# A change to a kernel

A Trainium2 kernel in raw Bass. Each change is traced through the code before it is run; then its result is given, and at the end why.

## The inputs

From the reference program:

~~~python
D_MODEL = 1024
BATCH = 1
SEQ = 256
DEPTH = 2
ROPE_THETA = 500000.0
NORM_EPS = 1e-6
QBLOCK = 128
N_BRANCH = 3
MLA_HEADS = 8
MLA_NOPE = 64
MLA_ROPE = 32
MLA_V = 64
MLA_Q_RANK = 384
MLA_KV_RANK = 256
HEAD_DIM = 64
PARTIAL_ROT_DIM = HEAD_DIM // 4
DIL_CONFIGS = ((128, 1), (512, 4), (2048, 16))
DIL_GROUPS = len(DIL_CONFIGS)
DIL_HEADS = 6
DIFF_HEADS = 4
D_FF = 2816
CONV_WIDTH = 3
GATE_COLS = N_BRANCH * D_MODEL
MLA_COLS = MLA_Q_RANK + MLA_KV_RANK + MLA_ROPE
DIL_COLS = DIL_GROUPS * 3 * DIL_HEADS * HEAD_DIM
DIFF_COLS = 3 * DIFF_HEADS * 2 * HEAD_DIM
IN_COLS = GATE_COLS + MLA_COLS + DIL_COLS + DIFF_COLS
SPLITS = [GATE_COLS, GATE_COLS + MLA_COLS, GATE_COLS + MLA_COLS + DIL_COLS]
MLA_OUT = MLA_HEADS * MLA_V
DIL_OUT = DIL_HEADS * HEAD_DIM
DIFF_OUT = DIFF_HEADS * 2 * HEAD_DIM
kernel_name = 'hybrid_mla_dilated_diff_encoder'
_drawn_inputs = setup_inputs
def setup_inputs(seed: int = 0) -> dict:
    key = jax.random.key(seed)
    ks = jax.random.split(key, 24)
    f32 = jnp.float32
    def nrm(k, shape, scale):
        return jax.random.normal(k, shape, f32) * scale
    def gain(k, n):
        return 1.0 + 0.02 * jax.random.normal(k, (DEPTH, n), f32)
    x = jax.random.normal(ks[0], (BATCH, SEQ, D_MODEL), f32)
    positions = jnp.arange(SEQ, dtype=jnp.int32)[None, :] + jax.random.randint(ks[1], (BATCH, 1), 0, 1024, dtype=jnp.int32)
    return {
        'x': x,
        'positions': positions,
        'attn_pre_norm': gain(ks[2], D_MODEL),
        'w_in': nrm(ks[3], (DEPTH, D_MODEL, IN_COLS), D_MODEL ** -0.5),
        'mla_q_norm': gain(ks[4], MLA_Q_RANK),
        'mla_w_uq': nrm(ks[5], (DEPTH, MLA_Q_RANK, MLA_HEADS * (MLA_NOPE + MLA_ROPE)), MLA_Q_RANK ** -0.5),
        'mla_kv_norm': gain(ks[6], MLA_KV_RANK),
        'mla_w_ukv': nrm(ks[7], (DEPTH, MLA_KV_RANK, MLA_HEADS * (MLA_NOPE + MLA_V)), MLA_KV_RANK ** -0.5),
        'diff_lambda': nrm(ks[8], (DEPTH, 4, HEAD_DIM), 0.1),
        'diff_subln': gain(ks[9], 2 * HEAD_DIM),
        'w_branch_mla': nrm(ks[10], (DEPTH, MLA_OUT, D_MODEL), MLA_OUT ** -0.5),
        'w_branch_dil': nrm(ks[11], (DEPTH, DIL_OUT, D_MODEL), DIL_OUT ** -0.5),
        'w_branch_diff': nrm(ks[12], (DEPTH, DIFF_OUT, D_MODEL), DIFF_OUT ** -0.5),
        'w_out': nrm(ks[13], (DEPTH, D_MODEL, D_MODEL), D_MODEL ** -0.5),
        'attn_post_norm': gain(ks[14], D_MODEL),
        'ffn_pre_norm': gain(ks[15], D_MODEL),
        'w_up': nrm(ks[16], (DEPTH, D_MODEL, 2 * D_FF), D_MODEL ** -0.5),
        'ffn_conv': nrm(ks[17], (DEPTH, CONV_WIDTH, 2 * D_FF), CONV_WIDTH ** -0.5),
        'w_down': nrm(ks[18], (DEPTH, D_FF, D_MODEL), D_FF ** -0.5),
        'ffn_post_norm': gain(ks[19], D_MODEL),
    }
def setup_inputs(seed=0):
    import zlib
    import numpy as np
    out = dict(_drawn_inputs(seed))
    spreads = {}
    factors = {'mla_q_norm': 8.0,
     'mla_kv_norm': 8.0,
     'ffn_post_norm': 3.623,
     'diff_lambda': 3.863,
     'diff_subln': 8.0}
    for name, (base, spread) in spreads.items():
        noise = np.random.default_rng([zlib.crc32(name.encode()), seed]).standard_normal(out[name].shape)
        drawn = base * np.exp(spread * noise) if base else spread * noise
        out[name] = __import__('jax').numpy.asarray(drawn.astype(out[name].dtype))
    for name, factor in factors.items():
        out[name] = (out[name] * factor).astype(out[name].dtype)
    return out
~~~

## The kernel

This version passes the check below. Parts that the changes do not touch are left out, as marked.

~~~python
from contextlib import ExitStack
import math
import numpy as np
import concourse.bass as bass
from concourse import mybir
F32 = mybir.dt.float32
F32R = mybir.dt.float32r
BF16 = mybir.dt.bfloat16
I32 = mybir.dt.int32
ALU = mybir.AluOpType
ACT = mybir.ActivationFunctionType
AX = mybir.AxisListType
P = 128
D = 1024
SEQ = 256
DEPTH = 2
NT = SEQ // P
KD = D // P
EPS = 1e-6
MLA_H, NOPE, ROPE, MLA_V = 8, 64, 32, 64
QK_M = NOPE + ROPE
# ... lines 22 to 25 left out
D_FF = 2816
FT = D_FF // P
MLA0 = 3 * D
DIL0 = MLA0 + MLA_COLS
DIFF0 = DIL0 + DIL_G * 3 * DIL_H * HD
MLA_SCALE = float(QK_M) ** -0.5
SCALE = float(HD) ** -0.5
MASKED = -(2.0 ** 100)
# ... lines 34 to 40 stand in the diff
NU = D_FF // 256
def plan_pieces():
    pieces = []
    for c in range(2):
        pieces += [("mla", c, k, 4, 336) for k in (0, 4)]
    pieces += [("diff", 0, k, 4, 512) for k in (0, 4)]
    pieces += [("diff", 1, 0, 4, 512), ("uq", 0, 0, 3, 384), ("diff", 1, 4, 4, 512), ("uq", 1, 0, 3, 384)]
    pieces += [("diff", 2, 0, 4, 512), ("ukv", 0, 0, 2, 512), ("diff", 2, 4, 4, 512), ("ukv", 1, 0, 2, 512)]
# ... lines 49 to 63 left out
PIECES = plan_pieces()
NPIECE = len(PIECES)
OUT0 = PIECES.index(("out", 0, 0, 4, 512))
UP0 = PIECES.index(("up", 0, 0, 8, 256))
# ... lines 68 to 70 left out
def staged_by(n):
    kind, c, k0, nk, _ = PIECES[n]
    if kind in ("uq", "ukv") or (k0 + nk == 8 and ((kind == "diff" and c < 2) or (kind == "dil" and c % 3 < 2))):
# ... lines 74 to 78 left out
def plan_steps():
# ... lines 80 to 129 left out
    s.append(("tp", 26))
    w()
    s.append(("tp", 27))
    w()
    s.append(("pv", 10))
    while n < PIECES.index(("out", 0, 0, 4, 512)):
        w()
# ... lines 137 to 143 stand in the diff
    return s
STEPS = plan_steps()
T_ORDER = [x for x in STEPS if x[0] in ("tq", "tp", "td")]
T_OF = {x: n for n, x in enumerate(T_ORDER)}
# ... lines 148 to 150 left out
def plan_tiles():
    tiles, first = [], {}
    for n, (kind, c, k0, nk, cols) in enumerate(PIECES):
# ... lines 154 to 157 left out
        first[n] = len(tiles)
# ... lines 159 to 162 left out
TILES, FIRST_TILE = plan_tiles()
NTILE = len(TILES)
assert NTILE % NB == 0
BY_DVE = ("bmla", "bdiff", "bdil", "out", "down")
# ... lines 167 to 174 left out
def completing_piece(m):
    kind, c = TILES[m][0:2]
    return max(n for n, x in enumerate(PIECES) if x[0] == kind and (kind == "down" or x[1] == c))
DONE_ORDER = sorted(range(NTILE), key=lambda m: (completing_piece(m), m))
def full_count(m):
    return sum(1 for x in DONE_ORDER[:DONE_ORDER.index(m) + 1] if x not in GROUP_END)
def emptied(n):
    who = "dve" if TILES[n][0] in BY_DVE else "act"
    if TILES[n][0] in ("out", "down"):
# ... lines 184 to 189 stand in the diff
          if kind in ("uq", "ukv") or (kind == "diff" and c < 2) or (kind == "dil" and c % 3 < 2)]
STAGE_OF = {n: s for s, n in enumerate(STAGED)}
# ... lines 192 to 200 stand in the diff
    out, rest = [], 2 * math.pi
    for _ in range(3):
        e = math.floor(math.log2(rest))
        q = 2.0 ** (e - 7)
        c = math.floor(rest / q) * q
        out.append(c)
# ... lines 207 to 210 left out
def build_trunk(nc, a, out):
    with ExitStack() as ctx:
        def sb(name, shape, dt=F32, scope=ctx):
            return scope.enter_context(nc.sbuf_tensor(name, shape, dt))
        def sem(name):
            return ctx.enter_context(nc.semaphore(name))
        sb("pad_512", [P, 96])
        x = sb("x_rows", [P, NT, D])
        hT_hi = sb("hT_hi", [P, KD, SEQ], F32R)
        hT_lo = sb("hT_lo", [P, KD, SEQ], F32R)
# ... lines 221 to 223 left out
        post_gain = sb("post_gain", [P, D])
        ident = sb("ident", [P, P])
# ... lines 226 to 228 left out
        par_all = sb("par_all", [P, DEPTH, NPAR])
# ... lines 230 to 232 left out
        minus_half = sb("minus_half", [P, 1])
# ... lines 234 to 236 left out
        mean_squares = sb("mean_squares", [P, 6])
        roots = sb("roots", [P, 6])
        sb("pad_512_b", [P, 32])
        with ExitStack() as one:
# ... lines 241 to 244 left out
            mla_seq = sb("mla_seq", [P, NT, 704], scope=one)
# ... lines 246 to 255 left out
        with ExitStack() as two:
# ... lines 257 to 260 left out
            merged = sb("merged", [P, NT, D], scope=two)
            sb("pad_merged", [P, 256], scope=two)
            sb("pad_two", [P, NT * DIL_G * 384 + SRING * 512], scope=two)
            xn = sb("x_normed", [P, NT, D], scope=two)
# ... lines 265 to 286 left out
        bank = [ctx.enter_context(nc.psum_tensor(f"bank{i}", [P, 512], F32)) for i in range(8)]
# ... lines 288 to 295 left out
        ss = small[:, 0:8]
# ... lines 297 to 305 left out
        raw_landed = [sem(f"raw_landed{i}") for i in range(RING)]
        hi_done, lo_done, piece_used = sem("hi_done"), sem("lo_done"), sem("piece_used")
        tile_full, tile_emptied_act, tile_emptied_dve = sem("tile_full"), sem("tile_emptied_act"), sem("tile_emptied_dve")
        roped = sem("roped")
        turn_full, turn_hi, turn_emptied = sem("turn_full"), sem("turn_hi"), sem("turn_emptied")
        t_full, t_emptied = sem("t_full"), sem("t_emptied")
        score_full, max_done, exp_done, probs_ready = sem("score_full"), sem("max_done"), sem("exp_done"), sem("probs_ready")
        o_full, o_hi, o_emptied = sem("o_full"), sem("o_hi"), sem("o_emptied")
        diff_rows, diff_hi, diff_lo = sem("diff_rows"), sem("diff_hi"), sem("diff_lo")
        squares, rstd_done = sem("squares"), sem("rstd_done")
        ffn_squares, xn_done = sem("ffn_squares"), sem("xn_done")
# ... lines 317 to 323 stand in the diff
        gelu_done, g_ready, g_hi_done, g_lo_done = sem("gelu_done"), sem("g_ready"), sem("g_hi_done"), sem("g_lo_done")
        gain_landed = sem("gain_landed")
        x_landed = sem("x_landed")
        positions_landed, parameters_landed, par_turned = sem("positions_landed"), sem("parameters_landed"), sem("par_turned")
        attn_gain_landed = sem("attn_gain_landed")
        lambda_landed = sem("lambda_landed")
        ident_ready, distance_ready, class_ready, masks_ready = sem("ident_ready"), sem("distance_ready"), sem("class_ready"), sem("masks_ready")
        angles, tables, lam_sums, lam_exps = sem("angles"), sem("tables"), sem("lam_sums"), sem("lam_exps")
        seeded = sem("seeded")
        par_ready, out_landed = sem("par_ready"), sem("out_landed")
        slot_claimed, key_claimed = sem("slot_claimed"), sem("key_claimed")
# ... lines 335 to 339 left out
        def weight_source(l, kind, c, k0, nk, cols):
            if kind in ("mla", "diff", "dil", "gate"):
                c0 = {"mla": MLA0 + 336 * c, "diff": DIFF0 + 512 * c, "dil": DIL0 + 384 * c, "gate": 512 * c}[kind]
                src = a["w_in"]
            elif kind == "uq":
                src, c0 = a["mla_w_uq"], 384 * c
            elif kind == "ukv":
                src, c0 = a["mla_w_ukv"], 512 * c
            elif kind in ("bmla", "bdil", "bdiff"):
                src, c0 = a["w_branch_" + kind[1:]], 0
            elif kind == "out":
                src, c0 = a["w_out"], 512 * c
            elif kind == "up":
                src, c0 = a["w_up"], (c % 2) * D_FF + 256 * (c // 2)
            else:
                src, c0, k0 = a["w_down"], 0, 2 * c
            view = src.rearrange("l (k p) n -> l p k n", p=P)
            return view[l, :, k0:k0 + nk, c0:c0 + cols]
        def cut(buf, n):
            nk, cols = PIECES[n][3:5]
            return buf[:, n % RING, 0:nk * cols].rearrange("p (k n) -> p k n", k=nk)
        def own_order(cols):
            return cols.rearrange("p (j r) -> p r j", r=4)
        def by_class(cols):
            return cols.rearrange("p (r j) -> p r j", r=4)
        def own_order2(cols):
            return cols.rearrange("p (c j r) -> p c r j", c=2, r=4)
        def by_class2(cols):
            return cols.rearrange("p (c r j) -> p c r j", c=2, r=4)
        def class_rows(dram):
            view = dram[0].rearrange("(j r) d -> r j d", r=4)
            return [(slice(64 * (r % 2), 64 * (r % 2) + 64), r // 2, view[r]) for r in range(4)]
        def wait_tile(eng, l, m):
            if m in GROUP_END:
# ... lines 374 to 379 stand in the diff
                    s = slice(h * 512, h * 512 + 512)
                    part, t_of, dst = class_rows(out)[2 * t + r_odd]
                    eng.wait_ge(x_ready, X_START + 8 * DEPTH - 4 + 2 * t + h + 1)
                    eng.dma_start(dst[:, s], x[part, t_of, s]).then_inc(out_landed, 16)
# ... lines 384 to 403 left out
        def _(pool):
# ... lines 405 to 415 left out
            for t in range(NT):
                for h in range(2):
# ... lines 418 to 424 left out
                    pool.drain()
            for t in range(NT):
                for g in range(2):
                    c0 = SEQ + P * g
                    nc.gpsimd.memset(mask[0:64, t, c0 + 64:c0 + 128], MASKED)
                    pool.drain()
                    nc.gpsimd.memset(mask[64:128, t, c0:c0 + 64], MASKED)
                    pool.drain()
            def rope(view, heads, first, half, t):
                step = 16 // half
                xr = view[:, :, first:first + 2 * half].rearrange("p h (s f) -> p h s f", s=2)
                shape = [P, heads, 2, half]
                c = cosT[:, t, ::step].rearrange("p (a b f) -> p a b f", a=1, b=1).broadcast_to(shape)
                s = sinT[:, t, ::step].rearrange("p (a b f) -> p a b f", a=1, b=1).broadcast_to(shape)
                n = heads * 2 * half
                ca = rope_a[:, 0:n].rearrange("p (h s f) -> p h s f", h=heads, s=2)
                sa = rope_b[:, 0:n].rearrange("p (h s f) -> p h s f", h=heads, s=2)
                nc.gpsimd.tensor_tensor(ca, xr, c, ALU.mult)
                nc.gpsimd.tensor_tensor(sa, xr, s, ALU.mult)
# ... lines 444 to 449 stand in the diff
                pool.drain()
                nc.gpsimd.tensor_tensor(half_rstd, rstd_attn, half[:].broadcast_to([P, 2]), ALU.mult).then_inc(rstd_done, 1)
                if l == 0:
                    pool.wait_ge(class_ready, 1)
                    for t in range(NT):
                        nc.gpsimd.tensor_tensor(mask[:, t, 384:512], mask[:, t, 384:512], other_class, ALU.add)
                    pool.drain().then_inc(masks_ready, 1)
# ... lines 457 to 459 left out
                for n in DONE_ORDER:
                    kind, c, _, t = TILES[n]
                    if kind == "mla" and c == 1:
                        pool.drain()
                        pool.wait_ge(tile_emptied_act, l * N_ACT + emptied(n)[1])
                        rope(mla_seq[:, t:t + 1, 640:672], 1, 0, 16, t)
                        if t == NT - 1:
                            pool.drain()
                            pool.wait_ge(latent_means, l + 1)
                            nc.gpsimd.tensor_tensor(inverse_roots[:, 0:4], mean_eps[:, 0:4], minus_half[:].broadcast_to([P, 4]), ALU.pow).then_inc(latent_roots, 1)
                    if n not in STAGE_OF:
                        continue
                    pool.drain()
# ... lines 473 to 476 left out
                    elif kind == "ukv":
                        pool.sem_inc(key_claimed, 1)
                        kr = mla_seq[:, t:t + 1, 640:672].broadcast_to([P, 4, ROPE])
                        nc.gpsimd.tensor_copy(st[:, 0:384].rearrange("p (h w) -> p h w", h=4)[:, :, NOPE:QK_M], kr).then_inc(roped, 1)
                    elif kind == "diff":
                        rope(st.rearrange("p (h w) -> p h w", h=8), 8, 0, 8, t).then_inc(roped, 1)
                    else:
# ... lines 484 to 492 stand in the diff
            act.dma_start(*gain_rows(*GAINS[0])).then_inc(attn_gain_landed, 16)
            positions = a["positions"][0, :].rearrange("(j t h) -> h j t", t=NT, h=2)
            for h in range(2):
                act.dma_start(pos_i[64 * h:64 * h + 64, :], positions[h], allow_slow_non_contiguous=True).then_inc(positions_landed, 16)
# ... lines 497 to 505 left out
            def split_hi(l, n):
                nk, cols = PIECES[n][3:5]
                act.wait_ge(raw_landed[n % RING], (l * (NPIECE // RING) + (n // RING + 1)) * 16)
                act.wait_ge(piece_used, l * NPIECE + (n + 1))
                nc.scalar.activation(w_hi[:, n % RING, 0:nk * cols], raw[:, n % RING, 0:nk * cols], ACT.Copy).then_inc(hi_done, 1)
            def empty_tile(l, n):
# ... lines 512 to 515 left out
                src = bank[n % NB]
                wait_tile(act, l, n)
                if n in STAGE_OF:
# ... lines 519 to 521 left out
                    dst = stage[:, s % SRING, :]
# ... lines 523 to 541 left out
            def empty_t(l, key):
# ... lines 543 to 546 left out
                if what == "tq":
                    kind, c, h, t = TILES[STAGED[i]]
                    rows = slice(t * P, (t + 1) * P)
                    if kind == "uq" or kind == "ukv":
                        dst = (mla_qT if kind == "uq" else mla_kT)[0:QK_M, 4 * c:4 * c + 4, rows]
                        nc.scalar.activation(dst, T_BANK[0:QK_M, :].rearrange("p (h q) -> p h q", h=4), ACT.Copy,
                                             scale=MLA_SCALE if kind == "uq" else 1.0).then_inc(t_emptied, 1)
                    elif kind == "diff":
                        dst = (diff_qT if c == 0 else diff_kT)[:, :, rows]
                        nc.scalar.activation(dst, T_BANK[:].rearrange("p (h q) -> p h q", h=4), ACT.Copy,
                                             scale=SCALE if c == 0 else 1.0).then_inc(t_emptied, 1)
                    else:
                        dst = (dil_qT if c % 3 == 0 else dil_kT)[:, :, c // 3, rows]
                        nc.scalar.activation(dst, T_BANK[:, 0:384].rearrange("p (h q) -> p h q", h=3), ACT.Copy,
                                             scale=SCALE if c % 3 == 0 else 1.0).then_inc(t_emptied, 1)
                elif what == "tp":
# ... lines 563 to 565 left out
                    else:
                        pair, qt, part = dil_place(i)
# ... lines 568 to 575 left out
                    else:
                        nc.scalar.activation(probsT[:, slot, :, qt * P:qt * P + P], T_BANK[:].rearrange("p (b q) -> p b q", b=4),
                                             ACT.Copy).then_inc(t_emptied, 1)
                else:
                    nc.scalar.activation(diff_o[:, i, :], T_BANK[:], ACT.Copy, scale=par_all[:, l, G_SUB:G_SUB + 1]).then_inc(t_emptied, 1)
                    act.wait_ge(t_emptied, BASE + l * NTB + (n + 1))
                    nc.scalar.activation(diff_oT[:, 0, :, i * P:i * P + P], diff_o[:, i, :].rearrange("p (h q) -> p h q", h=4),
                                         ACT.Copy).then_inc(diff_hi, 1)
            def empty_turn(l, what):
# ... lines 585 to 588 left out
                for b, (k0, nk) in enumerate(TURN_BANKS[what]):
                    m = TURN_BEFORE[what] + b
                    if what == "attn" and l == 0 and b == 1:
                        split_hi(l, 0)
                    if what == "attn" and l == 0 and b == 3:
                        split_hi(l, 1)
                    act.wait_ge(turn_full, l * NTURN + (m + 1))
                    src = bank[4 + b]
                    if what == "merged":
# ... lines 598 to 610 stand in the diff
                act.wait_ge(x_ready, X_START + l * 8)
                for t in range(NT):
                    last = nc.scalar.activation(xn[:, t, :], x[:, t, :], ACT.Square, scale=1.0 / 32, accum_out=ss[:, 2 * t:2 * t + 1])
                last.then_inc(squares, 1)
            def post_square(l, which, t, h):
                wait_tile(act, l, post_tile(which, t, h))
                nc.scalar.activation(xn[:, t, h * 512:h * 512 + 512], bank[post_tile(which, t, h) % NB][:], ACT.Square, scale=1.0 / 32,
                                     accum_out=ss[:, 4 + 2 * t + h:5 + 2 * t + h]).then_inc(post_squares, 1)
            def pre_square(l, t):
                for h in range(2):
# ... lines 621 to 632 stand in the diff
                for step in STEPS:
                    what = step[0]
                    if what == "pre":
                        if l:
                            split_hi(l, 1)
                        pre_attn(l)
                    elif what == "tables" and l == 0:
                        rope_tables()
                    elif what == "lambda":
                        act.dma_start(post_gain[:], a["attn_post_norm"][l, :].partition_broadcast(P)).then_inc(gain_landed, 16)
                        if l == 0:
# ... lines 644 to 659 stand in the diff
                                post_square(l, 1, t, h)
                    elif what == "latent":
                        for t in range(NT):
                            act.wait_ge(tile_emptied_act, l * N_ACT + 4)
                            nc.scalar.activation(xn[:, t, 0:Q_RANK], mla_seq[:, t, 0:Q_RANK], ACT.Square,
                                                 accum_out=ss[:, 2 * t:2 * t + 1])
                            nc.scalar.activation(xn[:, t, 512:512 + KV_RANK], mla_seq[:, t, Q_RANK:Q_RANK + KV_RANK], ACT.Square,
                                                 accum_out=ss[:, 2 * t + 1:2 * t + 2]).then_inc(lat_squares, 1)
# ... lines 668 to 695 left out
                    elif what == "w":
                        n = step[1]
                        kind, c, k0, nk, cols = PIECES[n]
# ... lines 699 to 703 left out
                        if kind == "up":
# ... lines 705 to 708 left out
                            for j in range(2):
                                ch = 22 * b + 2 * u + j
                                last = nc.scalar.activation(conv[:, u % 2, b, j * SEQ:(j + 1) * SEQ],
                                                            bank[4 + c % 4][:, j * SEQ:(j + 1) * SEQ], ACT.Copy,
                                                            scale=par_all[:, l, 44 + ch:45 + ch])
# ... lines 714 to 727 left out
        def _(dve):
# ... lines 729 to 785 left out
            def lambda_parameters():
# ... lines 787 to 790 left out
                dve.drain()
            def split_lo(l, n):
                nk, cols = PIECES[n][3:5]
                s = slice(0, nk * cols)
                dve.wait_ge(hi_done, l * NPIECE + (n + 1))
                V.tensor_tensor(w_lo[:, n % RING, s], raw[:, n % RING, s], w_hi[:, n % RING, s].bitcast(F32), ALU.subtract).then_inc(lo_done, 1)
            def empty_turn(l, what):
                for b, (k0, nk) in enumerate(TURN_BANKS[what]):
                    m = TURN_BEFORE[what] + b
                    if what == "attn" and l == 0 and b == 1:
                        split_lo(l, 0)
                    if what == "attn" and l == 0 and b == 3:
                        split_lo(l, 1)
                    dve.wait_ge(turn_hi, l * NTURN + (m + 1))
                    src = bank[4 + b]
                    if what == "merged":
                        last = V.scalar_tensor_tensor(out=hT_lo[:, k0:k0 + 2, :], in0=src[:].rearrange("p (k q) -> p k q", k=2), scalar=0.5,
# ... lines 808 to 821 stand in the diff
                    dve.wait_ge(t_full, l * NTB + (T_OF[("tp", 2 * p - 1)] + 1))
                    if p == 8:
                        dve.wait_ge(masks_ready, 1)
                for i in (2 * p, 2 * p + 1):
# ... lines 826 to 830 left out
                    else:
                        qt = dil_place(i)[1]
                        V.tensor_tensor_reduce(out=probs[:, b, :], in0=S_BANK[b][:], in1=mask[:, qt, :], scale=-1.0, scalar=3.0e38,
                                               op0=ALU.add, op1=ALU.min, accum_out=negmax[:, 2 * b:2 * b + 1]).then_inc(max_done, 1)
            def normalise(l, i):
# ... lines 836 to 839 left out
                dve.drain()
# ... lines 841 to 858 left out
            def empty_o(l, g):
# ... lines 860 to 866 left out
                else:
                    pair = g - 8
                    dve.wait_ge(o_hi, l * 7 + (5 + pair))
                    V.tensor_tensor(dil_oT[:, pair, 1, :], O_BANK[:, 0:SEQ], dil_oT[:, pair, 0, :].bitcast(F32), ALU.subtract).then_inc(o_emptied, 1)
                if 4 <= g < 8:
                    h = g - 4
                    dve.drain()
                    cols = diff_o[:, :, h * P:(h + 1) * P]
                    squares_of = head_squares[:].rearrange("p (t d) -> p t d", t=NT)
                    V.tensor_tensor(squares_of, cols, cols, ALU.mult)
                    dve.drain()
                    V.tensor_reduce(ss[:, h:8:4], squares_of, AX.X, ALU.add)
                if g == 7:
                    dve.drain()
                    V.tensor_scalar(mean_eps[:, 0:8], ss[:, 0:8], 1.0 / P, EPS, ALU.mult, ALU.add).then_inc(head_means, 1)
            def normalise_heads(l):
                dve.wait_ge(head_roots, l + 1)
                for t in range(NT):
                    rows = diff_o[:, t, :].rearrange("p (h d) -> p h d", h=4)
                    V.tensor_tensor(rows, rows, inverse_roots[:, 4 * t:4 * t + 4].rearrange("p (h o) -> p h o", o=1).broadcast_to([P, 4, P]),
                                    ALU.mult).then_inc(diff_rows, 1)
# ... lines 888 to 901 stand in the diff
                j = ROOT[which, t]
                dve.drain()
                dve.wait_ge(roots_ready, l * 6 + (j + 1))
                for h in range(2):
                    s = slice(h * 512, h * 512 + 512)
                    V.scalar_tensor_tensor(out=x[:, t, s], in0=post_scratch(which, t)[:, s], scalar=roots[:, j:j + 1], in1=x[:, t, s],
                                           op0=ALU.mult, op1=ALU.add).then_inc(x_ready, 1)
            def empty_branch(l, n):
                kind = PIECES[n][0]
                f = first_of(n)
                for m in range(f, f + 4):
                    h, t = TILES[m][2:4]
                    s = slice(h * 512, h * 512 + 512)
                    g0 = {"bmla": 0, "bdil": D, "bdiff": 2 * D}[kind] + h * 512
                    wait_tile(dve, l, m)
                    if kind == "bmla":
                        V.scalar_tensor_tensor(out=merged[:, t, s], in0=gates[:, t, g0:g0 + 512], scalar=1.0, in1=bank[m % NB][:],
                                               op0=ALU.add, op1=ALU.mult).then_inc(tile_emptied_dve, 1)
# ... lines 920 to 927 left out
            for l in range(DEPTH):
                if l:
                    split_lo(l, 0)
                for step in STEPS:
# ... lines 932 to 939 left out
                    elif what == "params" and l == 0:
                        other_parameters()
                    elif what == "lambda" and l == 0:
                        lambda_sums()
# ... lines 944 to 970 stand in the diff
                        V.tensor_scalar(mean_eps[:, 0:4:2], ss[:, 0:4:2], 1.0 / Q_RANK, EPS, ALU.mult, ALU.add)
                        V.tensor_scalar(mean_eps[:, 1:4:2], ss[:, 1:4:2], 1.0 / KV_RANK, EPS, ALU.mult, ALU.add)
                        dve.drain().then_inc(latent_means, 1)
                        dve.wait_ge(latent_roots, l + 1)
                        for t in range(NT):
                            for j, (c0, n) in enumerate(((0, Q_RANK), (Q_RANK, KV_RANK))):
                                last = V.tensor_scalar(mla_seq[:, t, c0:c0 + n], mla_seq[:, t, c0:c0 + n], inverse_roots[:, 2 * t + j:2 * t + j + 1], None, ALU.mult)
# ... lines 978 to 992 left out
                    elif what == "w":
                        n = step[1]
                        kind, c, k0, nk, cols = PIECES[n]
# ... lines 996 to 1003 left out
                        elif kind == "up":
                            u, b = c // 2, c % 2
                            dve.wait_ge(conv_mid, l * 2 * NU + (c + 1))
                            for j in range(2):
                                ch = 22 * b + 2 * u + j
                                o = j * SEQ
                                cv, src = conv[:, u % 2, b, :], bank[4 + c % 4]
# ... lines 1011 to 1027 left out
        def _(pe):
            PE = nc.tensor
            pe.sem_inc(piece_used, RING)
            pe.wait_ge(ident_ready, 1)
            def keep_clock(steps, into):
                for _ in range(steps):
                    PE.transpose(into, ident[:], ident[:])
# ... lines 1035 to 1052 left out
            def rows(hi, lo, k, t):
                return hi[:, k, t * P:(t + 1) * P], lo[:, k, t * P:(t + 1) * P]
            def lhs_of(kind, c, k, t):
# ... lines 1056 to 1059 left out
                if kind == "ukv":
                    return rows(latT_hi, latT_lo, 3 + k, t)
                if kind == "bmla":
                    return mla_oT[:, k, 0, t * P:(t + 1) * P], mla_oT[:, k, 1, t * P:(t + 1) * P]
                if kind == "bdiff":
                    return diff_oT[:, 0, k, t * P:(t + 1) * P], diff_oT[:, 1, k, t * P:(t + 1) * P]
                if kind == "bdil":
                    return dil_oT[:, k, 0, t * P:(t + 1) * P], dil_oT[:, k, 1, t * P:(t + 1) * P]
# ... lines 1068 to 1074 stand in the diff
                pe.wait_ge(turn_emptied, l * NTURN + (TURN_BEFORE[what] + kk // 2 + 1))
            def use_first(n):
                hi, lo = cut(w_hi, n), cut(w_lo, n)
                k0, cols = PIECES[n][2], PIECES[n][4]
                left = [(k0 + k, t) for k in range(4) for t in range(NT)]
                if n == 0:
                    pe.wait_ge(hi_done, 1)
                    for kk, t in left[0:4]:
                        wait_turned(0, "mla", 0, kk)
# ... lines 1084 to 1092 left out
                for kk, t in left:
                    wait_turned(0, "mla", 0, kk)
# ... lines 1095 to 1098 left out
            def use_piece(l, n):
# ... lines 1100 to 1102 left out
                kind, c, k0, nk, cols = PIECES[n]
# ... lines 1104 to 1106 left out
                hi, lo = cut(w_hi, n), cut(w_lo, n)
                pe.wait_ge(lo_done, l * NPIECE + (n + 1 + RING))
                if kind == "up":
                    u, b = c // 2, c % 2
                    if c >= 4:
# ... lines 1112 to 1119 stand in the diff
                    last.then_inc(piece_used, 1)
                    return
                halves = 2 if cols == 1024 else 1
                width = cols // halves
# ... lines 1124 to 1130 left out
                if kind == "bmla" or kind == "bdil":
                    pe.wait_ge(o_emptied, BASE + l * NPV + (4 if kind == "bmla" else NPV))
                if kind == "bdiff":
                    pe.wait_ge(diff_lo, l * 2 + 2)
                for m in range(f, f + NT * halves):
                    h, t = TILES[m][2:4]
                    if start:
                        if m >= NB:
                            who, count = emptied(m - NB)
# ... lines 1140 to 1145 left out
                    for part in parts:
                        hi, lo = cut(w_hi, part), cut(w_lo, part)
# ... lines 1148 to 1159 left out
            def turn(l, what):
# ... lines 1161 to 1163 left out
                else:
                    pe.wait_ge(turn_emptied, l * NTURN + before)
# ... lines 1166 to 1168 left out
                if what == "merged":
                    pe.wait_ge(o_emptied, BASE + l * NPV + NPV)
                    pe.wait_ge(t_emptied, BASE + l * NTB + NTB)
# ... lines 1172 to 1176 left out
                for b, t in order:
                    k0, nk = banks[b]
                    h = b // 2
                    if b == 0 and what in WAITS and (l or what != "attn"):
                        keep_clock(WAITS[what][t], bank[7][:, 3 * P:4 * P])
                    if b % 2 == 0:
# ... lines 1183 to 1193 stand in the diff
                    if t == NT - 1:
# ... lines 1195 to 1200 stand in the diff
                if key == ("tq", 0):
                    pe.wait_ge(turn_emptied, l * NTURN + 7)
                return t_bank(n)
            def wait_heads(l, i):
                if i < 8:
                    need = [("uq", i // 4), ("ukv", i // 4)]
# ... lines 1207 to 1211 left out
                pe.wait_ge(t_emptied, BASE + l * NTB + (last + 1))
            def scores(l, p):
# ... lines 1214 to 1235 left out
                else:
                    pair, qt = dil_place(2 * p)[0:2]
                    q = slice(qt * P, qt * P + P)
                    for g in range(DIL_G):
                        cols = slice(0, SEQ) if g == 0 else slice(P + g * P, 2 * P + g * P)
# ... lines 1241 to 1246 left out
            def products(l, g):
# ... lines 1248 to 1265 left out
                else:
                    pair = g - 8
# ... lines 1268 to 1280 left out
            for l in range(DEPTH):
                for step in STEPS:
                    what = step[0]
                    if what == "turn":
# ... lines 1285 to 1290 stand in the diff
                        scores(l, step[1])
                    elif what == "pv":
                        products(l, step[1])
                    elif what == "tq":
                        s = step[1]
                        T_BANK = wait_t(l, step)
# ... lines 1297 to 1306 left out
                    elif what == "tp":
                        i = step[1]
                        T_BANK = wait_t(l, step)
# ... lines 1310 to 1320 left out
ROOT = {key: j for j, key in enumerate(((0, 0), ("pre", 0), (0, 1), ("pre", 1), (1, 0), (1, 1)))}
def post_tile(which, t, h):
    return NTILE - 4 + 2 * t + h if which else NTILE - 8 + 2 * h + t
def first_of(n):
    kind, c = PIECES[n][0:2]
# ... lines 1326 to 1346 left out
~~~

## The check

Each version is built for the chip and then run in the instruction-level simulator with its race detector on. The run must end, and the outputs must be finite and agree with the reference within bounds. A version can fail by a data race, a semaphore race, a deadlock, NaN or inf, wrong values, a read of memory that it has not written, or a refusal by the build. The simulator fills memory that was never written with NaN and refuses most reads of bytes that still belong to an earlier tile. The race detector takes semaphore waits and drains, with what follows from them, as order. Queue order serves between TensorE's matmuls and transposes, except in the row-tile case below; on another engine it does not order a compute instruction's write after an earlier compute instruction's read, whatever the distance. It also counts as data races, when nothing orders them, two engines on one PSUM bank and 32-partition quadrant, reads included; two matmuls from different row tiles of one tiling mode into one bank and quadrant; and two Pool instructions in which different Q7 cores both read or both write the same 16 partitions, the cores being counted from each operand's start partition. A wait on an engine's compute instruction covers its earlier compute instructions. Most reads of SBUF or PSUM bytes last written under another tensor's name are refused, padding included.

## Change 1, to the kernel above

~~~diff
--- before.py
+++ after.py
@@ -34,7 +34,8 @@
 NB = 4
 X_START = 4
 BASE = 1
-WAITS = {"attn": (4, 14, 22), "ffn": (12, 24, 6)}
+WAITS = {"attn": (4, 14, 22)}
+MID_WAIT = 24
 WARM_UP = 12
 WARM_UP_LOAD = 14
 RING = 3
@@ -137,7 +138,7 @@
     s.append(("turn", "merged"))
     for _ in range(4):
         w()
-    s += [("mid",), ("turn", "ffn")]
+    s.append(("mid",))
     while n < NPIECE:
         w()
     s.append(("end",))
@@ -184,6 +185,8 @@
         while n + 1 < NTILE and TILES[n + 1][0] == TILES[n][0]:
             n += 1
     return who, sum(1 for m in DONE_ORDER[:DONE_ORDER.index(n) + 1] if (TILES[m][0] in BY_DVE) == (who == "dve"))
+def emptied_by_dve(m):
+    return sum(1 for x in DONE_ORDER[:DONE_ORDER.index(m) + 1] if TILES[x][0] in BY_DVE)
 N_DVE = sum(1 for x in TILES if x[0] in BY_DVE)
 N_ACT = NTILE - N_DVE
 STAGED = [n for n, (kind, c, h, t) in ((n, TILES[n]) for n in DONE_ORDER)
@@ -192,9 +195,12 @@
 NSTAGE = len(STAGED)
 SRING = 4
 TURN_BANKS = {"attn": [(0, 2), (2, 2), (4, 2), (6, 2)], "merged": [(0, 2), (2, 2), (4, 2), (6, 2)],
-              "ffn": [(0, 2), (2, 2), (4, 2), (6, 2)], "latent": [(0, 2), (2, 2), (4, 1)]}
+              "latent": [(0, 2), (2, 2), (4, 1)]}
 TURN_BEFORE = {"attn": 0, "latent": 4, "merged": 7, "ffn": 11}
-NTURN = 15
+NTURN = 19
+FFN_FULL = [(t, pair) for t in range(NT) for pair in range(4)]
+FFN_HI = FFN_FULL
+FFN_LO = [(0, 0), (0, 1), (1, 0), (1, 1), (0, 2), (1, 2), (0, 3), (1, 3)]
 NPAR = 3 * FT * 2 + 22 + 1
 PRE_A, PRE_F, G_Q, G_KV, G_SUB, LAM = 132, 140, 148, 151, 153, 154
 def pieces_2pi():
@@ -317,7 +323,7 @@
         lat_squares, lat_normed = sem("lat_squares"), sem("lat_normed")
         attn_means, latent_means, latent_roots = sem("attn_means"), sem("latent_means"), sem("latent_roots")
         head_means, head_roots = sem("head_means"), sem("head_roots")
-        means_ready, roots_ready = sem("means_ready"), sem("roots_ready")
+        roots_ready = sem("roots_ready")
         merged_ready = sem("merged_ready")
         post_squares, x_ready = sem("post_squares"), sem("x_ready")
         conv_mid, conv_done = sem("conv_mid"), sem("conv_done")
@@ -374,6 +380,10 @@
                 eng.wait_ge(piece_used, l * NPIECE + (RING + GROUP_END[m] + 1))
             else:
                 eng.wait_ge(tile_full, l * NFULL + full_count(m))
+        def turned_bank(t, k):
+            return bank[((0, 1, 6, 7), (2, 3, 0, 1))[t][k // 2]][:, (k % 2) * P:(k % 2 + 1) * P]
+        def tile_tokens(cols, t):
+            return cols.rearrange("p (j r) -> p j r", r=4)[:, :, 2 * t:2 * t + 2]
         def store_rows(eng, r_odd):
             for t in range(NT):
                 for h in range(2):
@@ -444,6 +454,15 @@
                 pool.drain()
                 nc.gpsimd.tensor_tensor(xr[:, :, 0, :], ca[:, :, 0, :], sa[:, :, 1, :], ALU.subtract)
                 return nc.gpsimd.tensor_tensor(xr[:, :, 1, :], ca[:, :, 1, :], sa[:, :, 0, :], ALU.add)
+            def root(l, key, squared, count, first):
+                j = ROOT[key]
+                pool.wait_ge(squared, count - 1)
+                nc.gpsimd.tensor_scalar(mean_squares[:, j:j + 1], ss[:, first:first + 1], EPS, None, ALU.add)
+                pool.wait_ge(squared, count)
+                pool.drain()
+                nc.gpsimd.tensor_tensor(mean_squares[:, j:j + 1], mean_squares[:, j:j + 1], ss[:, first + 1:first + 2], ALU.add)
+                pool.drain()
+                nc.gpsimd.tensor_tensor(roots[:, j:j + 1], mean_squares[:, j:j + 1], minus_half[:], ALU.pow).then_inc(roots_ready, 1)
             for l in range(DEPTH):
                 pool.wait_ge(attn_means, l + 1)
                 nc.gpsimd.tensor_tensor(rstd_attn, mean_eps[:, 0:2], minus_half[:].broadcast_to([P, 2]), ALU.pow)
@@ -484,9 +503,11 @@
                         rope(st[:, 0:384].rearrange("p (h w) -> p h w", h=6), 6, 0, 8, t).then_inc(roped, 1)
                 pool.wait_ge(head_means, l + 1)
                 nc.gpsimd.tensor_tensor(inverse_roots[:, 0:8], mean_eps[:, 0:8], minus_half[:].broadcast_to([P, 8]), ALU.pow).then_inc(head_roots, 1)
-                for j in range(6):
-                    pool.wait_ge(means_ready, l * 6 + (j + 1))
-                    nc.gpsimd.tensor_tensor(roots[:, j:j + 1], mean_squares[:, j:j + 1], minus_half[:], ALU.pow).then_inc(roots_ready, 1)
+                for t in range(NT):
+                    root(l, (0, t), post_squares, l * 8 + (t + 3), 4 + 2 * t)
+                    root(l, ("pre", t), ffn_squares, l * 2 * NT + (2 * t + 2), 2 * t)
+                for t in range(NT):
+                    root(l, (1, t), post_squares, l * 8 + (4 + 2 * t + 2), 4 + 2 * t)
         @block.scalar
         def _(act):
             act.sem_inc(t_emptied, BASE)
@@ -598,13 +619,17 @@
                         last = nc.scalar.activation(hT_hi[:, k0:k0 + 2, :], src[:].rearrange("p (k q) -> p k q", k=2), ACT.Copy, scale=0.5)
                     else:
                         dst = latT_hi if what == "latent" else hT_hi
-                        g0 = {"attn": PRE_A, "ffn": PRE_F, "latent": G_Q}[what]
+                        g0 = {"attn": PRE_A, "latent": G_Q}[what]
                         for k in range(nk):
-                            col, from_bank = dst[:, k0 + k, :], src[:, k * SEQ:(k + 1) * SEQ]
-                            if what == "ffn":
-                                col, from_bank = own_order(col), by_class(from_bank)
-                            last = nc.scalar.activation(col, from_bank, ACT.Copy,
+                            last = nc.scalar.activation(dst[:, k0 + k, :], src[:, k * SEQ:(k + 1) * SEQ], ACT.Copy,
                                                         scale=par_all[:, l, g0 + k0 + k:g0 + k0 + k + 1])
+                    last.then_inc(turn_hi, 1)
+            def ffn_hi(l, t, pairs):
+                for pair in pairs:
+                    act.wait_ge(turn_full, l * NTURN + (TURN_BEFORE["ffn"] + FFN_FULL.index((t, pair)) + 1))
+                    for k in (2 * pair, 2 * pair + 1):
+                        last = nc.scalar.activation(tile_tokens(hT_hi[:, k, :], t), turned_bank(t, k).rearrange("p (h j) -> p j h", h=2), ACT.Copy,
+                                                    scale=par_all[:, l, PRE_F + k:PRE_F + k + 1])
                     last.then_inc(turn_hi, 1)
             def pre_attn(l):
                 act.wait_ge(x_landed, 16 * 4)
@@ -621,12 +646,7 @@
                     act.wait_ge(x_ready, l * 8 + (X_START + 2 * t + h + 1))
                     last = nc.scalar.activation(xn[:, t, h * 512:h * 512 + 512], x[:, t, h * 512:h * 512 + 512], ACT.Square, scale=1.0 / 32,
                                                 accum_out=ss[:, 2 * t + h:2 * t + h + 1])
-                last.then_inc(ffn_squares, 1)
-            def pre_scale(l, t):
-                act.wait_ge(roots_ready, l * 6 + (ROOT["pre", t] + 1))
-                for h in range(2):
-                    s = slice(h * 512, h * 512 + 512)
-                    nc.scalar.activation(xn[:, t, s], x[:, t, s], ACT.Copy, scale=roots[:, ROOT["pre", t]:ROOT["pre", t] + 1]).then_inc(xn_done, 1)
+                    last.then_inc(ffn_squares, 1)
             for l in range(DEPTH):
                 if l:
                     split_hi(l, 0)
@@ -644,16 +664,16 @@
                             lambda_exps()
                     elif what == "turn":
                         empty_turn(l, step[1])
-                        if step[1] == "ffn":
-                            split_hi(l, UP0 + 1)
                     elif what == "mid":
                         post_square(l, 0, 0, 1)
                         pre_square(l, 0)
                         post_square(l, 0, 1, 1)
-                        pre_scale(l, 0)
+                        ffn_hi(l, 0, (0, 1))
                         pre_square(l, 1)
+                        ffn_hi(l, 0, (2, 3))
+                        ffn_hi(l, 1, range(4))
                         act.dma_start(post_gain[:], a["ffn_post_norm"][l, :].partition_broadcast(P)).then_inc(gain_landed, 16)
-                        pre_scale(l, 1)
+                        split_hi(l, UP0 + 1)
                     elif what == "end":
                         for t in range(NT):
                             for h in range(2):
@@ -808,14 +828,25 @@
                                                       in1=hT_hi[:, k0:k0 + 2, :].bitcast(F32), op0=ALU.mult, op1=ALU.subtract)
                     else:
                         hi, lo = (latT_hi, latT_lo) if what == "latent" else (hT_hi, hT_lo)
-                        g0 = {"attn": PRE_A, "ffn": PRE_F, "latent": G_Q}[what]
+                        g0 = {"attn": PRE_A, "latent": G_Q}[what]
                         for k in range(nk):
-                            lo_k, hi_k, from_bank = lo[:, k0 + k, :], hi[:, k0 + k, :].bitcast(F32), src[:, k * SEQ:(k + 1) * SEQ]
-                            if what == "ffn":
-                                lo_k, hi_k, from_bank = own_order(lo_k), own_order(hi_k), by_class(from_bank)
-                            last = V.scalar_tensor_tensor(out=lo_k, in0=from_bank, scalar=par_all[:, l, g0 + k0 + k:g0 + k0 + k + 1],
-                                                          in1=hi_k, op0=ALU.mult, op1=ALU.subtract)
+                            last = V.scalar_tensor_tensor(out=lo[:, k0 + k, :], in0=src[:, k * SEQ:(k + 1) * SEQ],
+                                                          scalar=par_all[:, l, g0 + k0 + k:g0 + k0 + k + 1],
+                                                          in1=hi[:, k0 + k, :].bitcast(F32), op0=ALU.mult, op1=ALU.subtract)
                     last.then_inc(turn_emptied, 1)
+            def ffn_lo(l, t, pair):
+                dve.wait_ge(turn_hi, l * NTURN + (TURN_BEFORE["ffn"] + FFN_HI.index((t, pair)) + 1))
+                for k in (2 * pair, 2 * pair + 1):
+                    last = V.scalar_tensor_tensor(out=tile_tokens(hT_lo[:, k, :], t), in0=turned_bank(t, k).rearrange("p (h j) -> p j h", h=2),
+                                                  scalar=par_all[:, l, PRE_F + k:PRE_F + k + 1],
+                                                  in1=tile_tokens(hT_hi[:, k, :], t).bitcast(F32), op0=ALU.mult, op1=ALU.subtract)
+                last.then_inc(turn_emptied, 1)
+            def pre_scale(l, t):
+                j = ROOT["pre", t]
+                dve.wait_ge(roots_ready, l * 6 + (j + 1))
+                for h in range(2):
+                    s = slice(h * 512, h * 512 + 512)
+                    V.tensor_scalar(xn[:, t, s], x[:, t, s], roots[:, j:j + 1], None, ALU.mult).then_inc(xn_done, 1)
             def negmax_of(l, p):
                 if p >= 8:
                     dve.wait_ge(score_full, l * 28 + (2 * p + 2))
@@ -888,14 +919,15 @@
             def pre_attn(l):
                 dve.wait_ge(squares, l + 1)
                 V.tensor_scalar(mean_eps[:, 0:2], ss[:, 0:4:2], EPS, None, ALU.add).then_inc(attn_means, 1)
-            def mean(key, first):
-                V.tensor_scalar(mean_squares[:, ROOT[key]:ROOT[key] + 1], ss[:, first:first + 1], ss[:, first + 1:first + 2], EPS,
-                                ALU.add, ALU.add).then_inc(means_ready, 1)
-            def post_gained(l, which, t, h):
+            def gained(which, t, h):
                 m = post_tile(which, t, h)
                 s = slice(h * 512, h * 512 + 512)
+                return V.tensor_tensor(post_scratch(which, t)[:, s], bank[m % NB][:], post_gain[:, s], ALU.mult)
+            def squares_of_half(l, which, t, h):
                 dve.wait_ge(post_squares, l * 8 + (which * 4 + (2 * t if which else t + h) + h + 1))
-                V.tensor_tensor(post_scratch(which, t)[:, s], bank[m % NB][:], post_gain[:, s], ALU.mult).then_inc(tile_emptied_dve, 1)
+            def post_gained(l, which, t, h):
+                squares_of_half(l, which, t, h)
+                gained(which, t, h).then_inc(tile_emptied_dve, 1)
             def post_scratch(which, t):
                 return square_ffn[:] if which else merged[:, t, :]
             def post_add(l, which, t):
@@ -944,27 +976,28 @@
                         lambda_parameters()
                     elif what == "turn":
                         empty_turn(l, step[1])
-                        if step[1] == "ffn":
-                            split_lo(l, UP0 + 1)
                         if step[1] == "merged":
                             split_lo(l, OUT0 + 1)
                     elif what == "mid":
                         for t in range(NT):
-                            dve.wait_ge(post_squares, l * 8 + (t + 3))
-                            mean((0, t), 4 + 2 * t)
-                            post_gained(l, 0, t, 1)
+                            wait_tile(dve, l, post_tile(0, t, 1))
+                            gained(0, t, 1).then_inc(tile_emptied_dve, 1)
                             post_add(l, 0, t)
-                            dve.wait_ge(ffn_squares, l * NT + (t + 1))
-                            mean(("pre", t), 2 * t)
+                            if t == 1:
+                                ffn_lo(l, 0, 0)
+                                ffn_lo(l, 0, 1)
+                            pre_scale(l, t)
+                        for t, pair in FFN_LO[2:]:
+                            ffn_lo(l, t, pair)
+                        split_lo(l, UP0 + 1)
                     elif what == "end":
                         for t in range(NT):
                             dve.drain()
                             if t == 0:
                                 dve.wait_ge(gain_landed, (l * 2 + 2) * 16)
                             post_gained(l, 1, t, 0)
-                            dve.wait_ge(post_squares, l * 8 + (4 + 2 * t + 2))
-                            mean((1, t), 4 + 2 * t)
-                            post_gained(l, 1, t, 1)
+                            wait_tile(dve, l, post_tile(1, t, 1))
+                            gained(1, t, 1).then_inc(tile_emptied_dve, 1)
                             post_add(l, 1, t)
                     elif what == "latent":
                         dve.wait_ge(lat_squares, l * 2 + 2)
@@ -1068,7 +1101,7 @@
                 u = c
                 return g_hi[:, u % 2, k * SEQ + t * P:k * SEQ + t * P + P], g_lo[:, u % 2, k * SEQ + t * P:k * SEQ + t * P + P]
             def wait_turned(l, kind, c, k):
-                what = {"mla": "attn", "uq": "latent", "ukv": "latent", "out": "merged", "up": "ffn"}.get(kind)
+                what = {"mla": "attn", "uq": "latent", "ukv": "latent", "out": "merged"}.get(kind)
                 if what is None or c != 0:
                     return
                 kk = k + 3 if kind == "ukv" else k
@@ -1112,8 +1145,9 @@
                         pe.wait_ge(conv_done, BASE + l * 2 * NU + (c - 3))
                     for j in range(2):
                         for k in range(8):
-                            if j == 0:
-                                wait_turned(l, kind, c, k)
+                            if c == 0 and j == 0 and k % 2 == 0:
+                                last_of = max(FFN_LO.index((t, k // 2)) for t in range(NT))
+                                pe.wait_ge(turn_emptied, l * NTURN + (TURN_BEFORE["ffn"] + last_of + 1))
                             last = passes(bank[4 + c % 4][:, j * SEQ:(j + 1) * SEQ],
                                           (hi[:, k, j * P:(j + 1) * P], lo[:, k, j * P:(j + 1) * P]),
                                           hT_hi[:, k, :], hT_lo[:, k, :], k == 0, k == 7)
@@ -1183,11 +1217,9 @@
                         if what == "attn":
                             pe.wait_ge(x_landed, 16 * 4)
                             pe.wait_ge(x_ready, l * 8 + (2 * t + h + 1))
-                        elif what == "ffn":
-                            pe.wait_ge(xn_done, l * 4 + (2 * t + h + 1))
                         elif what == "merged":
                             pe.wait_ge(merged_ready, l * 4 + (2 * h + t + 1))
-                    rows = {"latent": mla_seq, "merged": merged, "attn": x, "ffn": xn}[what]
+                    rows = {"latent": mla_seq, "merged": merged, "attn": x}[what]
                     for k in range(nk):
                         last = PE.transpose(bank[4 + b][:, k * SEQ + t * P:k * SEQ + t * P + P],
                                             rows[:, t, (k0 + k) * P:(k0 + k + 1) * P], ident[:])
@@ -1195,6 +1227,16 @@
                         last.then_inc(turn_full, 1)
                 if what in WAITS and (l or what != "attn"):
                     keep_clock(WAITS[what][NT], bank[3][:, 0:P])
+            def turn_ffn(l, t):
+                pe.wait_ge(tile_emptied_dve, BASE + l * N_DVE + emptied_by_dve(post_tile(0, 1, t)))
+                for k in range(KD):
+                    if k % 4 == 0:
+                        pe.wait_ge(xn_done, l * 4 + (2 * t + k // 4 + 1))
+                    if t == 1 and k in (4, 6):
+                        pe.wait_ge(turn_emptied, l * NTURN + (TURN_BEFORE["ffn"] + FFN_LO.index((0, k // 2 - 2)) + 1))
+                    last = PE.transpose(turned_bank(t, k), xn[:, t, k * P:(k + 1) * P], ident[:])
+                    if k % 2 == 1:
+                        last.then_inc(turn_full, 1)
             def wait_t(l, key):
                 n = T_OF[key]
                 pe.wait_ge(t_emptied, BASE + l * NTB + (max(n - 1, 0) if n < N_EARLY else n))
@@ -1285,6 +1327,10 @@
                         turn(l, step[1])
                     elif what == "params" and l == 0:
                         turn_parameters()
+                    elif what == "mid":
+                        turn_ffn(l, 0)
+                        keep_clock(MID_WAIT, bank[5][:, 0:P])
+                        turn_ffn(l, 1)
                     elif what == "w":
                         use_piece(l, step[1])
                     elif what == "score":
~~~

### Trace

1. Hunks, in order.
- `WAITS` loses "ffn"; `MID_WAIT = 24` added.
- Step ("turn","ffn") removed; "mid" stays.
- `emptied_by_dve(m)`: per-tile count on `tile_emptied_dve`.
- `NTURN` 15 to 19; `FFN_FULL`, `FFN_HI`, `FFN_LO` order the 8 new increments of `turn_full`, `turn_hi`, `turn_emptied`.
- `means_ready` removed.
- `turned_bank` (banks 0,1,6,7 for t=0; 2,3,0,1 for t=1), `tile_tokens`.
- Pool `root`: reads `ss`, writes `mean_squares`, `roots`; waits on `post_squares`, `ffn_squares`.
- ACT: `ffn_hi` added; `ffn_squares` per half; `pre_scale` removed; "mid" reordered.
- DVE: `ffn_lo`, `pre_scale` added; `mean` removed; `post_gained` split into `gained` and `squares_of_half`; h=1 in "mid" and "end" uses `wait_tile` and `gained`.
- PE: new wait in "up"; `turn_ffn`; `keep_clock` into `bank[5]`.

2. Counts. Turns per layer: 4 + 3 + 4 + 8 = 19 = `NTURN`, and `TURN_BEFORE["ffn"]` = 11 = 4 + 3 + 4. `ffn_squares` now rises 4 per layer; Pool waits `l*4 + 2t+1`, then `l*4 + 2t+2`: 1,2 and 3,4 in layer 0, 5 to 8 in layer 1. `roots_ready` rises in order (0,0), pre 0, (0,1), pre 1, (1,0), (1,1), which is `ROOT` 0..5. `xn_done` rises 4 per layer, matching `l*4 + 2t + k//4 + 1`. The counts agree.

3. `post_squares` order. From `squares_of_half`, which=0 gives `t + 2h + 1`: (t0,h0)=1, (t1,h0)=2, (t0,h1)=3, (t1,h1)=4; which=1 gives `4 + 2t + h + 1` = 5..8. For `root(l,(0,0),...)` count = 3: first wait 2 covers `ss[:,4]` (value 1), second wait 3 covers `ss[:,5]`. For t=1, waits 3 and 4 cover `ss[:,6]`, `ss[:,7]`. For (1,0): 5, 6; (1,1): 7, 8. Drains separate the three Pool instructions, all on 128 partitions from partition 0, SBUF only. Pool's operands are legal and ordered.

4. Banks of the post tiles. `NTILE % NB == 0`, so `post_tile(0,t,h) % 4 = 2h + t`: (0,0)→bank 0, (1,0)→1, (0,1)→2, (1,1)→3. `post_tile(1,t,h) % 4 = 2t + h`.

5. Removed waits in DVE "mid". The old code had `dve.wait_ge(post_squares, l*8 + (t+3))` and the same value inside `post_gained(l,0,t,1)`. Both are gone. Does anything else order DVE's read of the bank against ACT's?
- DVE, t=0: `wait_tile(dve, l, post_tile(0,0,1))`, then `V.tensor_tensor(merged[:,0,512:1024], bank[2][:], post_gain[:, s], mult)`.
- ACT, first of "mid": `post_square(l,0,0,1)`: `wait_tile(act, l, post_tile(0,0,1))`, then `activation(xn[...], bank[2][:], Square)`.
Both wait on the same PE event (`piece_used` or `tile_full`) and both read all 128 partitions of bank 2.

6. Is there an indirect order? DVE after ACT would need a DVE wait, before `gained(0,0,1)`, that follows from `post_squares` ≥ 3. The h=0 calls of `post_gained` wait only for values 1 and 2 by step 3; `roots_ready` ≥ 1, which does follow from value 3, is waited in `post_add`, after `gained`. ACT after DVE would need `tile_emptied_dve`; `post_square` has only `wait_tile`. The "w" branches of ACT (699–703) and DVE (996–1003) are left out; they are unchanged, and ACT issues this square after those steps. The printed lines give no order. The Trainium skill, "PSUM — Partial Sum Buffer", states that a ScalarE read and a VectorE read of one bank and quadrant collide, and the check counts two engines on one bank and quadrant as a race, reads included. Bank 2 in layer 0 is such a pair.

7. Same pattern later. t=1: DVE reads bank 3 after `pre_scale(l,0)`, which waited `roots_ready` ≥ 2, following from `ffn_squares` ≥ 2, that is `pre_square(l,0)`. ACT issues `post_square(l,0,1,1)` after that, so it is not covered: bank 3 is unordered too. In "end": DVE reads bank 1 after `post_squares` ≥ 5 only, while ACT's read of bank 1 is number 6; bank 3 after 7, while ACT's is number 8. Four unordered pairs per layer.

8. Deadlock in "mid"? ACT square → `post_squares` 3 → Pool root 0 → DVE `post_add(0)` → `x_ready` 5,6 → ACT `pre_square(0)` → root 1 → DVE `pre_scale(0)` → `xn_done` 1,2 → PE `turn_ffn(0)` → `turn_full` 12..15 → ACT `ffn_hi(0,(0,1))` → `turn_hi` 12,13. ACT's square of bank 3 precedes that, giving root 2; DVE `post_add(1)`, `ffn_lo(0,0)`, `ffn_lo(0,1)` → `turn_emptied` 12,13; ACT `pre_square(1)` → root 3 → `pre_scale(1)` → PE `turn_ffn(1)`, whose k=4,6 waits (12, 13) are already met → `turn_full` 16..19. ACT finishes `turn_hi` 14..19; DVE waits 16, 17, 14, 18, 15, 19. Every wait is reachable.

9. PE overwriting banks. `turn_ffn(l,0)` waits `emptied_by_dve(post_tile(0,1,0))`, DVE's read of bank 1; DVE's read of bank 0 must be earlier in `DONE_ORDER`, and both tiles complete at one piece, sorted by m. Those reads waited on ACT's squares 1 and 2, so banks 0,1 are free. `turn_ffn(l,1)` waits for DVE's read of bank 3, and `xn_done` ≥ 3 follows from root 3, after root 2's wait on `post_squares` 4, so ACT's reads of 2,3 are covered. Banks 0,1 are reused at k=4,6 after `turn_emptied` 12,13, which follow `turn_hi`. Banks 5,6,7 were last read by the "merged" turn, and `wait_turned` for "out" c=0 reaches `turn_emptied` 11 at k=6. These close.

10. Banks shared in the new turn. Each pair k=2p,2p+1 has its own bank; ACT reads after `turn_full`, DVE after `turn_hi`. The "up" matmuls wait `turn_emptied` 14, 15, 17, 19 for k = 0,2,4,6 in c=0, writing bank 4; banks 6,7 are first written at c=2,3, after the wait on 19. `hT_hi`/`hT_lo` columns are complete for both t at each wait.

11. Moved `pre_scale`. DVE writes `xn[:,t,:]` after `roots_ready` for ("pre",t), which follows both `pre_square` halves and the earlier ACT squares into `xn`. It reads `x` written by its own `post_add`; that root follows `x_ready`. `ss[:,4:8]` rewrites in "end" follow PE work behind `xn_done`, hence Pool's reads.

12. Indices. `class_rows` puts token 4j + r at partition 64(r%2) + j of tile r//2. A transposed column h·64 + j of tile t is token 4j + 2t + h; `tile_tokens` selects [j, 2t:2t+2], the source is "p (h j) -> p j h". Shapes [128,64,2] agree, so values are placed correctly.

13. Weighing. Counts, layout and progress hold. The fault is the dropped `post_squares` wait before the h=1 `gained`: ACT and DVE read one PSUM bank with only a common PE wait, on every schedule as far as ordering goes. First met is bank 2 in "mid" of layer 0, then bank 3, then banks 1 and 3 in "end". The forecast is a data race by PSUM bank conflict.

Verdict before the run: it fails with a data race (chance of passing: 4 in 100).

### Result

The version failed with a data race.

~~~text
PsumBankConflict: PSUM bank conflict (core 0): Activation READ(bank2) and the earlier DVE READ(bank2) both use PSUM bank 2, partitions 0-31, and nothing orders them: the earlier instruction is DVE instruction #286 and engine Activation is only synchronized with DVE instructions through #282.
Prior Instruction I-3286 : DVE TensorTensor wait:S[tile_full]>=35 out=[dt.float32@merged_set+512:[[2048, 128], [1, 512]]] in=[dt.float32@bank2_set:[[512, 128], [1, 512]], dt.float32@post_gain_set+512:[[1024, 128], [1, 512]]] op=AluOpType.mult  update:S[tile_emptied_dve]++1
Current Instruction I-1664 : ACT Activation wait:S[tile_full]>=35 out=[dt.float32@x_normed_set+512:[[2048, 128], [1, 512]], dt.float32@small_set+5:[[64, 128], [1, 1]]] in=[dt.float32@bank2_set:[[512, 128], [1, 512]], 0, 0.03125, 0] func=ActivationFunctionType.Square  update:S[post_squares]++1
~~~

## Trying a fix

Steps 5 to 7 found it: DVE #286, `gained(0, 0, 1)`, and ACT's Square I-1664 read bank 2, both after `tile_full` 35; ACT knows DVE only through #282. `post_gained` supplies the missing `post_squares` wait, in "mid" and likewise in "end".

~~~diff
--- before.py
+++ after.py
@@ -981,6 +981,5 @@
                     elif what == "mid":
                         for t in range(NT):
-                            wait_tile(dve, l, post_tile(0, t, 1))
-                            gained(0, t, 1).then_inc(tile_emptied_dve, 1)
+                            post_gained(l, 0, t, 1)
                             post_add(l, 0, t)
                             if t == 1:
@@ -997,6 +996,5 @@
                                 dve.wait_ge(gain_landed, (l * 2 + 2) * 16)
                             post_gained(l, 1, t, 0)
-                            wait_tile(dve, l, post_tile(1, t, 1))
-                            gained(1, t, 1).then_inc(tile_emptied_dve, 1)
+                            post_gained(l, 1, t, 1)
                             post_add(l, 1, t)
                     elif what == "latent":
~~~

The restored waits are `post_squares` 3 and 4 in "mid", 6 and 8 in "end", per layer, so each DVE read follows ACT's square of that bank. No count on `tile_emptied_dve` changes. ACT's square for t=1 needs only `post_add` of t=0, so no cycle appears. What remains is a second fault hidden so far, in the new turn's bank reuse or its interleaved columns; the trace of both holds. Chance of passing: 85 in 100.

The patched version passed the check.

The run confirms that the version with the four restored waits passes the check; the patch also drops the two `wait_tile` lines, and each restored wait follows ACT's own `wait_tile` for the same tile; no run tested the "mid" or the "end" hunk alone, and the patched version was not run on a chip. The patch cures the fault. It gives up starting DVE's h=1 gain beside ACT's square. Another place to mend, which no run tested, was `post_square`, with a wait on `tile_emptied_dve` for h=1 only: for h=0 DVE waits for that square first, and the two waits would deadlock. In the forecast, 3, 4, 6 and 8 are layer 0's values; layer 1 adds 8.

## Why change 1 failed

The check's rule decides: two engines on one PSUM bank and quadrant must be ordered, reads included, and a wait on their common producer orders neither reader against the other. Before the change, the `post_squares` wait in DVE's "mid" and "end" kept these reads apart.

A chip is harmed too when the reads overlap: the Trainium skill, "PSUM — Partial Sum Buffer", reports `PSUM_COLLISION` and mostly wrong data for a ScalarE read against a VectorE read.

The trace in hindsight. Steps 5 and 6 decided it, and they hold. Step 6 rested on the left-out "w" branches of ACT and DVE giving no order; the message settles that for the pair it names. Step 9 rested on the left-out h=0 calls of `post_gained`; the patched version leaves `turn_ffn` unchanged and passes. The pairs in step 7 were not shown to fail by a run; the patched version restores their waits.

To carry over. When a change replaces one engine's wait on another engine with a wait on their common producer, list every PSUM bank both engines read or write afterwards. Accesses by two engines to one bank and quadrant, two reads included, need an order between themselves, which a shared wait on the producer does not give.
